# A change to a kernel

A Trainium2 kernel in Tile. Each change is traced through the code before it is run; then its result is given, and at the end why.

## The inputs

From the reference program:

~~~python
D_MODEL = 2048
BATCH = 1
SEQ = 512
DEPTH = 2
D_FOURIER = D_MODEL // 2
FOURIER_GROUPS = 8
FOURIER_GROUP_DIM = D_FOURIER // FOURIER_GROUPS
V_HEAD_DIM = 128
D_ATTN = D_MODEL // 2
N_HEADS = D_ATTN // V_HEAD_DIM
QK_NOPE_DIM = 128
QK_ROPE_DIM = 64
QK_HEAD_DIM = QK_NOPE_DIM + QK_ROPE_DIM
Q_LORA_RANK = D_MODEL // 4
KV_LORA_RANK = D_MODEL // 8
D_MIX = D_FOURIER + D_ATTN
IN_SPLITS = (D_FOURIER, D_FOURIER, Q_LORA_RANK, KV_LORA_RANK, QK_ROPE_DIM, D_ATTN)
D_IN = sum(IN_SPLITS)
ROPE_THETA = 10000.0
Q_BLOCK = 128
NORM_EPS = 1e-6
DEEPNORM_ALPHA = (2 * DEPTH) ** 0.25
DEEPNORM_BETA = (8 * DEPTH) ** -0.25
kernel_name = "hybrid_fnet_mla_deepnorm_adaln"
_drawn_inputs = setup_inputs
def setup_inputs(seed: int = 0) -> dict:
    key = jax.random.key(seed)
    ks = jax.random.split(key, 16)
    f32 = jnp.float32
    x = jax.random.normal(ks[0], (BATCH, SEQ, D_MODEL), f32)
    c = jax.random.normal(ks[1], (BATCH, D_MODEL), f32)
    offs = jax.random.randint(ks[2], (BATCH, 1), 0, SEQ, dtype=jnp.int32)
    positions = (jnp.arange(SEQ, dtype=jnp.int32)[None, :] + offs).astype(jnp.int32)
    w_ada = jax.random.normal(ks[3], (DEPTH, D_MODEL, 3 * D_MODEL), f32) * D_MODEL ** -0.5
    b_ada = 0.02 * jax.random.normal(ks[4], (DEPTH, 3 * D_MODEL), f32)
    w_in = jax.random.normal(ks[5], (DEPTH, D_MODEL, D_IN), f32) * D_MODEL ** -0.5
    q_norm = 1.0 + 0.02 * jax.random.normal(ks[6], (DEPTH, Q_LORA_RANK), f32)
    w_q_b = jax.random.normal(ks[7], (DEPTH, Q_LORA_RANK, N_HEADS * QK_HEAD_DIM), f32) * Q_LORA_RANK ** -0.5
    kv_norm = 1.0 + 0.02 * jax.random.normal(ks[8], (DEPTH, KV_LORA_RANK), f32)
    w_kv_b = jax.random.normal(ks[9], (DEPTH, KV_LORA_RANK, N_HEADS * (QK_NOPE_DIM + V_HEAD_DIM)), f32) * KV_LORA_RANK ** -0.5
    w_fmix = jax.random.normal(ks[10], (DEPTH, FOURIER_GROUPS, FOURIER_GROUP_DIM, FOURIER_GROUP_DIM), f32) * FOURIER_GROUP_DIM ** -0.5
    w_out = jax.random.normal(ks[11], (DEPTH, D_MIX, D_MODEL), f32) * (D_MIX ** -0.5 * DEEPNORM_BETA)
    ln_g = 1.0 + 0.02 * jax.random.normal(ks[12], (DEPTH, D_MODEL), f32)
    ln_b = 0.02 * jax.random.normal(ks[13], (DEPTH, D_MODEL), f32)
    return {"x": x, "c": c, "positions": positions, "w_ada": w_ada, "b_ada": b_ada,
            "w_in": w_in, "q_norm": q_norm, "w_q_b": w_q_b, "kv_norm": kv_norm,
            "w_kv_b": w_kv_b, "w_fmix": w_fmix, "w_out": w_out, "ln_g": ln_g, "ln_b": ln_b}
def setup_inputs(seed=0):
    import zlib
    import numpy as np
    out = dict(_drawn_inputs(seed))
    spreads = {}
    factors = {'b_ada': 7.037, 'q_norm': 8.0, 'w_q_b': 4.681, 'kv_norm': 8.0}
    for name, (base, spread) in spreads.items():
        noise = np.random.default_rng([zlib.crc32(name.encode()), seed]).standard_normal(out[name].shape)
        drawn = base * np.exp(spread * noise) if base else spread * noise
        out[name] = __import__('jax').numpy.asarray(drawn.astype(out[name].dtype))
    for name, factor in factors.items():
        out[name] = (out[name] * factor).astype(out[name].dtype)
    return out
~~~

## The kernel

This version passes the check below. Parts that the changes do not touch are left out, as marked.

~~~python
import math
from contextlib import ExitStack
import concourse.bass as bass
import concourse.tile as tile
from concourse import mybir
from concourse.masks import make_identity
from concourse._compat import with_exitstack
F32 = mybir.dt.float32
F32R = mybir.dt.float32r
I32 = mybir.dt.int32
AF = mybir.ActivationFunctionType
ALU = mybir.AluOpType
AX = mybir.AxisListType
PSUM = bass.MemoryType.PSUM
DRAM = bass.MemoryType.DRAM
P = 128
S = 512
D = 2048
NT = S // P
NK = D // P
H = 8
G = 8
DEPTH = 2
DIN = 3904
U0, Z0, CQ0, CKV0, ZA0 = 0, 1024, 2048, 2560, 2880
EPS = 1e-6
ALPHA = (2 * DEPTH) ** 0.25
SCALE = 1.0 / math.sqrt(192)
TWO_PI = 2.0 * math.pi
# ... lines 30 to 32 left out
MAGIC = 12582912.0
class Unit:
    def __init__(self, load, conv):
        self.load_fn, self.conv_fn = load, conv
        self.raw = self.out = None
    def load(self):
        if self.raw is None:
            self.raw = self.load_fn()
    def conv(self):
        if self.out is None:
            self.load()
            self.out = self.conv_fn(self.raw)
class Stream:
    def __init__(self, ahead_raw, ahead):
        self.units, self.ar, self.ac, self.pos = [], ahead_raw, ahead, 0
        self.limit = None
    def ahead(self, raw, conv):
        self.ar, self.ac = raw, conv
    def add(self, u):
        self.units.append(u)
    def next(self):
        self.start(1)
        self.pos += 1
        return self.units[self.pos - 1].out
    def start(self, extra=0):
        i, n = self.pos, len(self.units) if self.limit is None else self.limit
        for j in range(i, min(n, i + extra + self.ac)):
            self.units[j].conv()
        for j in range(i, min(n, i + extra + self.ar)):
            self.units[j].load()
@with_exitstack
def trunk_kernel(ctx: ExitStack, tc: tile.TileContext, x, c, positions, w_ada, b_ada, w_in, q_norm,
                 w_q_b, kv_norm, w_kv_b, w_fmix, w_out, ln_g, ln_b, dft, chan, invf, odds, out):
    nc = tc.nc
    SZ = [1, 2, 3, 4, 6]
    LEADS = [0.5, 0.6, 0.7, 0.5, 0.5]
    ZP, ZL, AP, CP, G0, G1 = 0.3, 0.5, 1.2, 2.3, 0.8, 1.6
    DL0, DLY = 2, 3
    KO = 2
    NE, HA = 5, 2
    ROWS, LR = [0, 2, 1, 3], 600
    FW, UAH, UA0, YS = 2, 6, 4, 4
    XE, RN0, PL, WL = 8, 2, 1, 2
    V, A, GP, PE, SP = nc.vector, nc.scalar, nc.gpsimd, nc.tensor, nc.sync
    const = ctx.enter_context(tc.tile_pool(name="const", bufs=1))
    wrp = ctx.enter_context(tc.tile_pool(name="wrp", bufs=3))
    acp = ctx.enter_context(tc.tile_pool(name="acp", bufs=2))
    bp = ctx.enter_context(tc.tile_pool(name="bp", bufs=35))
    adp = ctx.enter_context(tc.tile_pool(name="adp", bufs=6))
    t2p = ctx.enter_context(tc.tile_pool(name="t2p", bufs=9))
    smp = ctx.enter_context(tc.tile_pool(name="smp", bufs=4))
    psa = ctx.enter_context(tc.tile_pool(name="psa", bufs=4, space=PSUM))
    psm = ctx.enter_context(tc.tile_pool(name="psm", bufs=4, space=PSUM))
    drp = ctx.enter_context(tc.tile_pool(name="drp", bufs=1, space=DRAM))
    uid = [0]
    def nm(s):
        uid[0] += 1
        return f"{s}{uid[0]}"
    def big(shape, dt=F32R):
        return bp.tile(shape, dt, tag="b", name=nm("b"))
    def wraw(shape):
        return wrp.tile(shape, F32, tag="wr", name=nm("wr"))
    def t2(shape, dt=F32):
        return t2p.tile(shape, dt, tag="t2", name=nm("t2"))
    def sm(n, tag):
        return smp.tile([P, n], F32, tag=tag, name=nm(tag), bufs=4 if tag in ('mx', 'ssum') else 2)
    def pa():
        return psa.tile([P, 512], F32, tag="pa", name=nm("pa"))
    def pm():
        return psm.tile([P, 512], F32, tag="pm", name=nm("pm"))
    def f(ap):
        return ap.bitcast(F32)
    def split(hi, lo, src):
        A.copy(hi, src)
        V.tensor_tensor(lo, src, f(hi), op=ALU.subtract)
    def mm3(o, lh, ll, rh, rl, first, last):
        PE.matmul(o, lh, rh, start=first, stop=False)
        PE.matmul(o, lh, rl, start=False, stop=False)
        PE.matmul(o, ll, rh, start=False, stop=last)
    ct = const.tile([P, NK], F32, name="ct")
    vec = t2([108, P])
    posi = const.tile([P, NT], I32, name="posi")
    invt = const.tile([P, 32], F32, name="invt")
# ... lines 116 to 122 left out
    for tb in range(NT):
        t = [big([P, 1024], F32) for _ in range(2)]
        for j in range(2):
            SP.dma_start(t[j], x[0, tb * P:(tb + 1) * P, j * 1024:(j + 1) * 1024])
            if small:
                SP.dma_start(*small.pop(0))
        xt.append(t)
    ident = const.tile([P, P], F32, name="ident")
    make_identity(nc, ident)
    odd = const.tile([1, 258], F32R, name="odd")
    GP.dma_start(odd, odds)
    identr = const.tile([P, P], F32R, name="identr")
    V.tensor_copy(identr, ident)
    mhalf = const.tile([P, 4], F32, name="mhalf")
    V.memset(mhalf, -0.5)
    cact = const.tile([P, NK], F32, name="cact")
    A.activation(cact, ct, AF.Silu)
    def rsqrt_eps(dst, src, n, tag, mul=1.0):
        t = sm(n, tag + "_v")
        V.tensor_scalar(t, src, mul, EPS, op0=ALU.mult, op1=ALU.add)
        GP.tensor_tensor(dst, t, mhalf[:, :n], op=ALU.pow)
    pv = pm()
    PE.transpose(out=pv[:, :108], in_=vec, identity=ident[:108, :108])
    vecT = const.tile([P, 108], F32, name="vecT")
    V.tensor_copy(vecT, pv[:, :108])
    for l in range(DEPTH):
        V.tensor_scalar(vecT[:, 48 * l + 16:48 * l + 32], vecT[:, 48 * l + 16:48 * l + 32], 1.0, None, op0=ALU.add)
    xs = drp.tile([S, D], F32, name="xs")
    szd = drp.tile([2 * H, P, S], F32, name="szd")
    gated = drp.tile([DEPTH, D], F32, name="gated")
    modT = [const.tile([P, 48], F32, name=f"modT{l}") for l in range(DEPTH)]
    def ada_load(l, r, nr, pieces):
        w, o = sum(n for _, n in pieces), 0
        if l == 0 and pieces[0][0] < SZ[0] * P:
            t = big([P, nr, w], F32)
        else:
            t = adp.tile([P, nr, w], F32, tag="ada", name=nm("ada"))
        for c0, n in pieces:
            (GP if l == 1 and c0 >= 32 * P else SP).dma_start(t[:, :, o:o + n],
                         w_ada[l].rearrange("(p r) c -> p r c", p=P)[:, r:r + nr, c0:c0 + n])
            o += n
        return t
    def ada_finish(l, red, c0, n, parts):
        m, b = (t.rearrange("p (a k) -> p a k", k=16)[:, c0 // 16:c0 // 16 + parts, c0 % 16:c0 % 16 + n]
                for t in (modT[l], vecT[:, 48 * l:48 * l + 48]))
        V.tensor_tensor(m, red.rearrange("p (a k) -> p a k", a=parts), b, op=ALU.add)
    def ada_tiles(l, pieces):
        nr = 1024 // sum(n for _, n in pieces)
        t = []
        for r0 in range(0, NK, nr):
            if r0 == 12:
                st.units[0].load()
            t.append(ada_load(l, r0, nr, pieces))
        return t
    late, gates_done = [], []
    def ada(l, pieces, cols, tiles=None):
# ... lines 179 to 181 left out
        acc = acp.tile([P, 1024], F32, tag="acc", name=nm("acc"))[:, :two * w].rearrange("p (a n) -> p a n", a=two)
        for r0 in range(0, NK, nr):
            t = tiles[r0 // nr] if tiles else ada_load(l, r0, nr, pieces)
            for r in range(r0, r0 + nr):
# ... lines 186 to 213 left out
        yield
    def finish_late(steps=None):
        for e in list(late):
            if steps is not None:
                e[0] -= steps
            if steps is None or e[0] <= 0:
                late.remove(e)
                e[1]()
    def pairs(k0, nk):
        return [(k, min(2, k0 + nk - k)) for k in range(k0, k0 + nk, 2)]
    STEPS = [(sum(SZ[:i]), n) for i, n in enumerate(SZ)]
    def first_blocks(k, nk):
        return ([(k * P, nk * P), (D + k * P, nk * P)],
                (k, nk, 2))
    def chunks(nk):
        return [min(4, nk - i) for i in range(0, nk, 4)]
    def background():
        for k0, nk in STEPS[1:]:
            for n in chunks(nk):
                yield from ada(0, *first_blocks(k0, n))
                k0 += n
        for l, lo, hi in ((0, 32, 48), (1, 0, 32), (1, 32, 48)):
            for c0 in range(lo, hi, 8):
                if (l, c0) == (1, 32):
                    yield True
                yield from ada(l, [(c0 * P, 1024)], (c0, 8, 1))
    bg = background()
    stop = [False]
    credit = [0.0]
    def bg_step(n):
        finish_late(1)
        credit[0] += n
        while credit[0] >= 0.999:
            credit[0] -= 1.0
            if not stop[0]:
                stop[0] = next(bg, False)
    def ln_stats(stats, tag):
        mv = sm(2, tag + "_mv")
        V.bn_aggr(mv, stats)
        rstd = sm(1, tag + "_rstd")
        rsqrt_eps(rstd, mv[:, 1:2], 1, tag)
        return mv, rstd
    def bns():
        return smp.tile([P, 4, 6], F32, tag="bns", name=nm("bns"))
    def normalise(t, sums=None):
        nmr, nmean = sm(1, 'nmr'), sm(1, 'nmean')
        if sums is not None:
            acc, rstd = sm(2, 'lnacc'), sm(1, 'ln_rstd')
            def junk():
                return adp.tile([P, 1024], F32, tag="ada", name=nm("junk"))
# ... lines 264 to 275 left out
        V.tensor_tensor(nmr, nmean, rstd, op=ALU.mult)
        for j in range(2):
            A.activation(t[j], t[j], AF.Identity, scale=rstd, bias=nmr)
    def transposed(xh, k):
        ps = pm()
        for tb in range(NT):
            PE.transpose(out=ps[:, tb * P:(tb + 1) * P],
                         in_=xh[tb][k // 8][:, (k % 8) * P:(k % 8) * P + P], identity=ident)
        return ps
    def make_h(l, src, k):
        t = t2([P, S])
        A.activation(t, src, AF.Identity, scale=modT[l][:, 16 + k:17 + k], bias=modT[l][:, k:k + 1])
        hk = big([P, 2, S])
        split(hk[:, 0], hk[:, 1], t)
        return hk
    for tb in range(NT):
        normalise(xt[tb])
    def dense(src, row0, col0, n, nr=2):
        def load():
            t = wraw([P, nr, n])
            SP.dma_start(t, src[row0:row0 + nr * P, col0:col0 + n].rearrange("(r p) c -> p r c", p=P))
            return t
        def conv(t):
            h, l = big([P, nr, n]), big([P, nr, n])
            split(h, l, t)
            return h, l
        return Unit(load, conv)
    orow = const.tile([P, NK], F32, name="orow")
    xacc = [None]
    def fold_unit(src, k, act=None):
        def load():
            t = wraw([P, 1024])
            SP.dma_start(t, src[k * P:(k + 1) * P, U0:U0 + 1024])
            return t
        def conv(t):
            if act is not None:
                h[k] = act(k)
            w, hi, lo = big([P, 1024], F32), big([P, 1024]), big([P, 1024])
            c = t.rearrange("p (g c) -> p g c", c=P)
            e = w[:, 0:512].rearrange("p (g c) -> p g c", c=64)
            V.tensor_tensor(e[:, :, 1:64], c[:, :, 1:64], c[:, :, 127:64:-1], op=ALU.add)
            V.tensor_tensor(w[:, 520:1024].rearrange("p (g c) -> p g c", c=63), c[:, :, 1:64], c[:, :, 127:64:-1],
                            op=ALU.subtract)
            A.copy(e[:, :, 0], c[:, :, 0])
            A.copy(w[:, 512:520], c[:, :, 64])
            split(hi, lo, w)
            r = orow[:, k:k + 1]
            if k == 0:
                xacc[0] = acp.tile([P, 1024], F32, tag="acc", name=nm("xacc"))
                V.tensor_scalar(xacc[0][:, :520], w[:, :520], r, None, op0=ALU.mult)
            else:
                V.scalar_tensor_tensor(out=xacc[0][:, :520], in0=w[:, :520], scalar=r, in1=xacc[0][:, :520],
                                       op0=ALU.mult, op1=ALU.add)
            return hi, lo
        return Unit(load, conv)
    def gcol(l, i):
        return vecT[:, 96 + 4 * l + i:97 + 4 * l + i]
    def kcol(l, i):
        return vecT[:, 104 + 2 * l + i:105 + 2 * l + i]
    def scaled(hi, lo, src, g):
        A.activation(hi, src, AF.Copy, scale=g)
        V.scalar_tensor_tensor(out=lo, in0=src, scalar=g, in1=f(hi), op0=ALU.mult, op1=ALU.subtract)
    def wq_unit(l, h0, nh, off, n):
        def load():
            t = wraw([P, 4, nh, n])
            for k in range(4):
                SP.dma_start(t[:, k], w_q_b[l, k * P:(k + 1) * P, :].rearrange(
                    "p (h c) -> p h c", c=192)[:, h0:h0 + nh, off:off + n])
            return t.rearrange("p k h c -> p k (h c)")
        def conv(t):
            s = [big([P, 2, 2, nh * n]) for _ in range(2)]
            for k in range(4):
                scaled(s[k // 2][:, 0, k % 2], s[k // 2][:, 1, k % 2], t[:, k], gcol(l, k))
            return lambda a, k: s[k // 2][:, a, k % 2]
        return Unit(load, conv)
    def wkv_unit(l, h0):
        def load():
            t = wraw([P, 2, 512])
            SP.dma_start(t, w_kv_b[l, :, h0 * 256:h0 * 256 + 512].rearrange("(k p) c -> p k c", p=P))
            return t
        def conv(t):
            s = [big([P, 2, 512]) for _ in range(2)]
            for k in range(2):
                scaled(s[k][:, 0], s[k][:, 1], t[:, k], kcol(l, k))
            return lambda a, k: s[k][:, a].rearrange("p (h s c) -> p h s c", h=2, s=2)
        return Unit(load, conv)
    st = Stream(4, 2)
    ends = []
    CQ, CKV = (CQ0, 512), (CKV0, 320)
    ZF = [(Z0, 512), (Z0 + 512, 512)]
    ZA = [(ZA0, 512), (ZA0 + 512, 512)]
    FIRST = [CQ, CKV] + ZF + ZA
    LAST = [CQ, CKV] + ZA + ZF
    def add_groups(src, groups):
        for c0, n in groups:
            for k2 in range(8):
                st.add(dense(src, k2 * 256, c0, n))
    for l in range(DEPTH):
        if l == 0:
            for k0, nk in STEPS:
                for g in FIRST if k0 + nk < NK else LAST:
                    for k, n in pairs(k0, nk):
                        st.add(dense(w_in[l], k * P, *g, n))
            for k in range(NK):
                st.add(fold_unit(w_in[l], k, lambda k: first_eo(k)))
            for k in range(2):
                st.add(wq_unit(l, 4 * k, 4, 128, 64))
        else:
            add_groups(w_in[l], [ZA[0], ZF[0]])
            for k in range(NK):
                st.add(fold_unit(w_in[l], k))
            add_groups(w_in[l], [ZF[1], CQ, CKV])
            for k2 in range(8):
                if k2 in (0, 4):
                    st.add(wq_unit(l, k2, 4, 128, 64))
                st.add(dense(w_in[l], k2 * 256, *ZA[1]))
        for h0 in range(0, H, 2):
            st.add(wkv_unit(l, h0))
            st.add(wq_unit(l, h0, 2, 0, 128))
        add_groups(w_out[l], [(c0, 512) for c0 in range(0, D, 512)])
        ends.append(len(st.units))
    def tm_half(banks, w, act, k0, n, first, last, tbs=range(NT)):
        wh, wl = w
        nr = wh.shape[1]
        for tb in tbs:
            ts = slice(tb * P, (tb + 1) * P)
            for i in range(nr):
                a = act[k0 + i]
                mm3(banks[tb][:, :n], a[:, 0, ts], a[:, 1, ts], wh[:, i], wl[:, i],
                    first and i == 0, last and i == nr - 1)
    def fm_half(banks, w, act, k0, first, last):
        wh, wl = w
        nr = wh.shape[1]
        for j in range(4):
            js = slice(j * P, (j + 1) * P)
            for i in range(nr):
                a = act[k0 + i]
                mm3(banks[j], wh[:, i, js], wl[:, i, js], a[:, 0], a[:, 1],
                    first and i == 0, last and i == nr - 1)
    def folded_constants(l):
        def keep(shape, dt=F32R):
            n[0] += 1
            if n[0] <= (6 if l else 4):
                return adp.tile(shape, dt, tag="ada", name=nm("fc"))
            return big(shape, dt)
        n = [0]
        cw, nq, dt = [[None, None], [None, None]], [], []
        cc = big([P, 2, P], F32)
        GP.dma_start(cc, chan.rearrange("a p c -> p a c"))
        wf = big([P, G, P], F32)
        SP.dma_start(wf, w_fmix[l].rearrange("g m d -> m g d"))
        for hf in range(2):
            for a in range(3):
                lhs = big([P, P], F32)
                if a < 2:
                    for d in range(2):
                        V.tensor_copy(lhs[:, d * 64:d * 64 + 64], cc[:, a, 0:64])
                else:
                    V.tensor_copy(lhs, cc[:, 0, 64:65].broadcast_to([P, P]))
                ps = pm()
                PE.matmul(ps, lhs, wf[:, hf * 4:hf * 4 + 4].rearrange("p g d -> p (g d)"), start=True, stop=True)
                t = keep([P, 2, 512])
                if a < 2:
                    GP.memset(f(t), 0.0)
                    for d in range(2):
                        rs = slice(d * 64, d * 64 + 64)
                        o, i = (x.rearrange("p (g e c) -> p g e c", e=2, c=P)[:, :, d] for x in (t[rs, 0], ps[rs]))
                        A.copy(o, i)
                        V.tensor_tensor(t[rs, 1].rearrange("p (g e c) -> p g e c", e=2, c=P)[:, :, d], i, f(o),
                                        op=ALU.subtract)
                    cw[a][hf] = t
                else:
                    for g in range(4):
                        cs, m = slice(g * P, g * P + P), ident[:, 120 + hf * 4 + g:121 + hf * 4 + g]
                        scaled(t[:, 0, cs], t[:, 1, cs], ps[:, cs], m)
                    nq.append(t)
        for k in range(2):
            t = keep([P, 2, S])
            for a in range(2):
                GP.dma_start(t[:, a], dft[a, k * P:(k + 1) * P, :])
            dt.append(t)
        return cw, nq, dt
    def rotary_tables():
        posf = const.tile([P, NT], F32, name="posf")
        V.tensor_copy(posf, posi)
        sin_t = const.tile([P, NT, 32], F32, name="sin_t")
        cos_t = const.tile([P, NT, 32], F32, name="cos_t")
# ... lines 463 to 467 left out
        V.tensor_scalar(turns, turns, MAGIC, None, op0=ALU.subtract)
# ... lines 469 to 473 left out
        V.tensor_tensor(cos_t, cos_t, cos_t, op=ALU.mult)
# ... lines 475 to 477 left out
    def make_xT(k0, k1):
        for k in range(k0, k1, 2):
            if k0 == 0:
                t = adp.tile([P, 2, S], F32, tag="ada", name=nm("xT"))
            else:
                t = big([P, 2, S], F32)
            for i in range(2):
                A.copy(t[:, i], transposed(xt, k + i))
            xT.append(t)
    pieces0, cols0 = first_blocks(0, SZ[0])
    make_xT(0, 2)
    tiles0 = ada_tiles(0, pieces0)
    st.units[0].conv()
    st.units[1].load()
    make_xT(2, XE)
    for _ in ada(0, pieces0, cols0, tiles0):
        pass
    st.units[1].conv()
    finish_late()
    h = [None] * NK
    for k in range(SZ[0]):
        h[k] = make_h(0, xT[k // 2][:, k % 2], k)
    st.start()
    make_xT(XE, NK)
    def first_eo(k):
        t, v = t2([P, S]), t2([P, S])
        A.activation(t, xT[k // 2][:, k % 2], AF.Identity, scale=modT[0][:, 16 + k:17 + k], bias=modT[0][:, k:k + 1])
        V.tensor_tensor(v[:, 0:256], t[:, 0:256], t[:, 256:512], op=ALU.add)
        V.tensor_tensor(v[:, 256:512], t[:, 0:256], t[:, 256:512], op=ALU.subtract)
        A.copy(orow[:, k:k + 1], v[:, 256:257])
        hk = big([P, 2, S])
        split(hk[:, 0], hk[:, 1], v)
        return hk
    def pair_h(p, k):
        ps = pm()
        t, v = t2([P, 2, 2, P]), t2([P, 2, 2, P])
        for i in range(2):
# ... lines 515 to 533 left out
    cw = dt = xh = None
    hold = [None]
    early = []
    for l in range(DEPTH):
        sums = {}
        def tm_group(g, work=lambda: None, ada=0):
            banks = [pa() for _ in range(NT)]
            for k2 in range(8):
                tm_half(banks, st.next(), h, k2 * 2, g[1], k2 == 0, k2 == 7)
                bg_step(ada)
                if k2 < 7:
                    work()
            return banks
        def first_group():
            banks = [pa() for _ in range(4)]
            def part(w, k0, p, last):
                wh, wl = w
                for j in range(4):
                    js = slice(j * P, (j + 1) * P)
                    o = banks[j].rearrange("p (x b t) -> p x b t", x=2, b=2)[:, :, p]
                    for i in range(2):
                        ah, al = (h[k0 + i][:, a].rearrange("p (x b t) -> p x b t", x=2, b=2)[:, :, p]
                                  for a in range(2))
                        mm3(o, wh[:, i, js], wl[:, i, js], ah, al, p == 0 and k0 + i == 0, last and i == 1)
            for k2 in range(NE):
                part(early[k2], k2 * 2, 0, False)
# ... lines 560 to 565 left out
            for k2 in range(NE, 8):
                fm_half(banks, st.next(), h, k2 * 2, False, k2 == 7)
            return banks
        def fm_group(work=lambda: None, ada=0):
            banks = [pa() for _ in range(4)]
            for k2 in range(8):
                fm_half(banks, st.next(), h, k2 * 2, k2 == 0, k2 == 7)
                bg_step(ada)
                if k2 < 7:
                    work()
            return banks
        yf = []
        def u_pass():
            e, o, b = [pa(), pa()], [pa(), pa()], [pm(), pm()]
            for k in range(NK):
                wh, wl = st.next()
                for p in range(2):
                    es, os_ = slice(p * P, p * P + P), slice(256 + p * P, 256 + p * P + P)
                    for bank, ts, cs in ((e[p], es, slice(256, 520)), (b[p], es, slice(0, 256)),
                                         (o[p], os_, slice(520, 1024))):
                        mm3(bank[:, :cs.stop - cs.start], h[k][:, 0, ts], h[k][:, 1, ts], wh[:, cs], wl[:, cs],
                            k == 0, k == NK - 1)
            un = big([P, 2, 2, 2, P])
            GP.memset(f(un), 0.0)
            ue, uo = [], []
            for p in range(2):
                t = big([P, 2, 512])
                split(t[:, 0, 256:512], t[:, 1, 256:512], e[p][:, 0:256])
                split(un[:, 0, p, 0, 120:128], un[:, 0, p, 1, 120:128], e[p][:, 256:264])
                ue.append(t)
            for p in range(2):
                t = big([P, 2, 8, 64])
                split(t[:, 0, :, 1:64], t[:, 1, :, 1:64], o[p][:, :504].rearrange("p (g c) -> p g c", c=63))
                for a in range(2):
                    V.memset(f(t[:, a, :, 0]), 0.0)
                uo.append(t.rearrange("p a g c -> p a (g c)"))
            for p in range(2):
                split(ue[p][:, 0, 0:256], ue[p][:, 1, 0:256], b[p][:, 0:256])
            onesr = t2([P, P], F32R)
            V.memset(f(onesr), 1.0)
            xa = big([P, 1024])
            xl = big([P, 1024])
            split(xa[:, :520], xl[:, :520], xacc[0][:, :520])
            xr = big([1, 2, 512])
            for c0, c1 in ((0, 256), (256, 520)):
                ps = pm()
                PE.matmul(ps[:, :c1 - c0], onesr, xa[:, c0:c1], start=True, stop=False)
                PE.matmul(ps[:, :c1 - c0], onesr, xl[:, c0:c1], start=False, stop=True)
                split(xr[0:1, 0, c0:c0 + 256], xr[0:1, 1, c0:c0 + 256], ps[0:1, 0:256])
                if c1 == 520:
                    split(un[0:1, 1, 0, 0, 120:128], un[0:1, 1, 0, 1, 120:128], ps[0:1, 256:264])
            return ue, uo, un, xr
        def fourier_folded(u):
            ue, uo, un, xr = u
            def cosines(dst, kk, rr, n):
                ps = pm()
                for k in range(2):
                    mm3(ps[:, 0:258], kk[k][0], kk[k][1], dt[k][:, 0, 0:258], dt[k][:, 1, 0:258], k == 0, False)
                for a in range(2):
                    PE.matmul(ps[:, 0:258], rr[a], odd, start=False, stop=a == 1)
                split(dst[:, 0, 0:n], dst[:, 1, 0:n], ps[:, 0:n])
            an = big([P, 2, S])
            cosines(an, [(un[:, 0, k, 0], un[:, 0, k, 1]) for k in range(2)], [un[0:1, 1, 0, a] for a in range(2)], 258)
            yield
            for b in range(4):
                bs = slice(b * P, b * P + P)
                at = big([P, 2, S])
                cosines(at, [(ue[k][:, 0, bs], ue[k][:, 1, bs]) for k in range(2)], [xr[0:1, a, bs] for a in range(2)], 257)
                ps = pm()
                for k in range(2):
                    mm3(ps[:, 0:256], uo[k][:, 0, bs], uo[k][:, 1, bs], dt[k][:, 0, 256:512], dt[k][:, 1, 256:512],
                        k == 0, k == 1)
                split(at[:, 0, 257:512], at[:, 1, 257:512], ps[:, 1:256])
                yield
                yf.append(big([P, 2, S], F32))
                for i in range(2):
                    g = 2 * b + i
                    y = yf[-1][:, i]
                    gs = slice((g % 4) * P, (g % 4) * P + P)
                    c, s_, n = cw[0][g // 4], cw[1][g // 4], nq[g // 4]
                    pp, pq = pm(), pm()
                    mm3(pp[:, 0:258], c[:, 0, gs], c[:, 1, gs], at[:, 0, 0:258], at[:, 1, 0:258], True, False)
                    mm3(pp[:, 0:258], n[:, 0, gs], n[:, 1, gs], an[:, 0, 0:258], an[:, 1, 0:258], False, True)
                    mm3(pq[:, 0:256], s_[:, 0, gs], s_[:, 1, gs], at[:, 0, 256:512], at[:, 1, 256:512], True, True)
                    ev = t2([P, 258])
                    A.copy(ev, pp[:, 0:258])
                    V.tensor_tensor(y[:, 1:256], ev[:, 1:256], pq[:, 1:256], op=ALU.subtract)
                    V.tensor_tensor(y[:, 257:512], ev[:, 1:256], pq[:, 1:256], op=ALU.add)
                    V.tensor_copy(y[:, 0:257:256], ev[:, 0:257:256])
                    yield
        def gates():
            for j in range(8):
                sz = t2([P, S])
                SP.dma_start(sz, szd[H + j])
                yj = yf[j // 2][:, j % 2]
                V.tensor_tensor(yj, yj, sz, op=ALU.mult)
                yield
        def unfolded(banks, dst):
            for j in range(4):
                t, z = t2([P, S]), t2([P, S])
                A.copy(t, banks[j])
                V.tensor_tensor(z[:, 0:256], t[:, 0:256], t[:, 256:512], op=ALU.add)
                V.tensor_tensor(z[:, 256:512], t[:, 0:256], t[:, 256:512], op=ALU.subtract)
                A.activation(z, z, AF.Silu, scale=0.5)
                SP.dma_start(szd[dst + j], z)
        def runner(gen, n=1):
            def run():
                for _ in range(n):
                    next(gen, None)
            return run
        def drain(gen):
            for _ in gen:
                pass
        def latent(src, n, nt):
            if l == 0 and nt == 320:
                p = src
            elif l == 0:
                t = [big([P, 2, nt], F32) for _ in range(2)]
                p = [t[tb // 2][:, tb % 2] for tb in range(NT)]
                for tb in range(NT):
                    A.copy(p[tb], src[tb])
            else:
                t = [big([P, 2, nt], F32) for _ in range(2)]
                p = [t[tb % 2][:, tb // 2] for tb in range(NT)]
                for tb in range(2):
                    b = t2([P, S])
                    A.copy(b[:, :nt], src[tb + 2][:, :nt])
                    V.tensor_tensor(p[tb], src[tb][:, :nt], b[:, :nt], op=ALU.add)
                    V.tensor_tensor(p[tb + 2], src[tb][:, :nt], b[:, :nt], op=ALU.subtract)
            half = 0.5 if l else 1.0
            ssq = sm(4, 'ssq')
            for tb in range(NT):
                junk = t2([P, 512])
                A.activation(junk[:, :n], p[tb][:, :n], AF.Square, accum_out=ssq[:, tb:tb + 1])
            rstd = sm(4, 'rrstd')
            rsqrt_eps(rstd, ssq, 4, 'rms', half * half / n)
            for tb in range(NT):
                V.tensor_scalar(p[tb][:, :n], p[tb][:, :n], rstd[:, tb:tb + 1], half, op0=ALU.mult, op1=ALU.mult)
            return p
        def to_feat(p, k):
            ps = pm()
            for tb in range(NT):
                PE.transpose(out=ps[:, tb * P:(tb + 1) * P], in_=p[tb][:, k * P:(k + 1) * P], identity=ident)
            t = big([P, 2, S])
            split(t[:, 0], t[:, 1], ps)
            return t
        def rotary_key(p):
            kr = t2([P, NT, 64])
            krt = t2([P, NT, 32])
            for tb in range(NT):
                x1, x2 = p[tb][:, 256:288], p[tb][:, 288:320]
                V.tensor_tensor(kr[:, tb, 0:32], x1, cos_t[:, tb], op=ALU.mult)
                V.tensor_tensor(krt[:, tb], x2, sin_t[:, tb], op=ALU.mult)
                V.tensor_tensor(kr[:, tb, 0:32], kr[:, tb, 0:32], krt[:, tb], op=ALU.subtract)
                V.tensor_tensor(kr[:, tb, 32:64], x2, cos_t[:, tb], op=ALU.mult)
                V.tensor_tensor(krt[:, tb], x1, sin_t[:, tb], op=ALU.mult)
                V.tensor_tensor(kr[:, tb, 32:64], kr[:, tb, 32:64], krt[:, tb], op=ALU.add)
            kb = big([P, 2, NT, 2, 64])
            if l == 0:
                split(kb[:, 0, :, 0], kb[:, 1, :, 0], kr)
            else:
                scaled(kb[:, 0, :, 0], kb[:, 1, :, 0], kr, 0.5)
            for a in range(2):
                V.tensor_copy(kb[:, a, :, 1], f(kb[:, a, :, 0]))
            return kb
        def transposed_key(kb):
            t = big([P, 2, S])
            for a in range(2):
                ps = pm()
                for tb in range(NT):
                    PE.transpose(out=ps[:, tb * P:(tb + 1) * P].bitcast(F32R),
                                 in_=kb[:, a, tb].rearrange("p d c -> p (d c)"), identity=identr)
                A.copy(t[:, a], ps)
            return t
        cq, ckv, krs = [], [], []
        def latent_q(src):
            p = latent(src, 512, 512)
            yield
            cq.extend(to_feat(p, k) for k in range(4))
        def latent_kv(src):
            p = latent(src, 256, 320)
            kb = rotary_key(p)
            yield
            ckv.extend(to_feat(p, k) for k in range(2))
            yield
            krs.append(transposed_key(kb))
        y = []
        qrs, vs, qs, ks = {}, {}, {}, {}
        def rotary_queries(n):
            pending = []
            for i, (hh, tb) in enumerate((hh, tb) for hh in range(0, H, 4) for tb in range(NT)):
                if i > 0 and i % n == 0:
                    yield
                    while pending:
                        pending.pop(0)()
                if tb == 0:
                    wr = st.next()
                    qr = [big([P, 2, S]) for _ in range(2)]
                    for j in range(4):
                        qrs[hh + j] = qr[j // 2][:, j % 2]
                ts = slice(tb * P, (tb + 1) * P)
                ps = pm()
                for k in range(4):
                    mm3(ps[:, 0:256], cq[k][:, 0, ts], cq[k][:, 1, ts], wr(0, k), wr(1, k), k == 0, k == 3)
                pr = ps[:, 0:256].rearrange("p (h c) -> p h c", c=64)
                cb = cos_t[:, tb:tb + 1].broadcast_to([P, 4, 32])
                sb = sin_t[:, tb:tb + 1].broadcast_to([P, 4, 32])
                qs_ = t2([P, 4, 64])
                qt = t2([P, 4, 32])
                V.tensor_tensor(qs_[:, :, 0:32], pr[:, :, 0:32], cb, op=ALU.mult)
                V.tensor_tensor(qt, pr[:, :, 32:64], sb, op=ALU.mult)
                V.tensor_tensor(qs_[:, :, 0:32], qs_[:, :, 0:32], qt, op=ALU.subtract)
                V.tensor_tensor(qs_[:, :, 32:64], pr[:, :, 32:64], cb, op=ALU.mult)
                V.tensor_tensor(qt, pr[:, :, 0:32], sb, op=ALU.mult)
                V.tensor_tensor(qs_[:, :, 32:64], qs_[:, :, 32:64], qt, op=ALU.add)
                qb = t2([P, 4, 2, 64], F32R)
                scaled(qb[:, :, 0], qb[:, :, 1], qs_, SCALE)
                def transposes(qb=qb, qr=qr, ts=ts):
                    pt = pm()
                    for j in range(4):
                        PE.transpose(out=pt[:, j * P:(j + 1) * P].bitcast(F32R),
                                     in_=qb[:, j].rearrange("p a c -> p (a c)"), identity=identr)
                    for j in range(2):
                        A.copy(qr[j][:, :, ts], pt[:, j * 256:j * 256 + 256].rearrange("p (h t) -> p h t", h=2))
                pending.append(transposes)
            yield
            while pending:
                pending.pop(0)()
# ... lines 794 to 824 left out
        def scores(hd, qh):
# ... lines 826 to 841 left out
            return es
        def probs_T(es):
            pts = []
            for kp in range(2):
# ... lines 846 to 856 left out
        def weighted(hd, qh, pts):
            if qh == 0:
                sz = t2([P, S])
                SP.dma_start(sz, szd[hd])
                pys[hd] = (pm(), sz)
            py, sz = pys[hd]
            for kb in range(NT):
                v, t = vs[hd, kb], pts[kb // 2]
                mm3(py[:, qh * 256:qh * 256 + 256], v[:, 0], v[:, 1], t[:, 0, kb % 2], t[:, 1, kb % 2],
                    kb == 0, kb == 3)
            if qh == 1:
                yg = t2([P, S])
                V.tensor_tensor(yg, py, sz, op=ALU.mult)
                t = big([P, 2, S])
                split(t[:, 0], t[:, 1], yg)
                y.append(t)
        def spill(zg, zs):
            for j in range(4):
                SP.dma_start(szd[zg * 4 + j], zs[j])
        if l == 0:
            for step, (k0, nk) in enumerate(STEPS):
                final = k0 + nk == NK
                if step > 0:
                    finish_late()
                for k in range(k0, k0 + nk) if step else ():
                    h[k] = make_h(0, xT[k // 2][:, k % 2], k)
                left = [0 if final else float(sum(NK // (1024 // (256 * n)) for n in chunks(STEPS[step + 1][1])))]
                pace = left[0] / (6.0 * len(pairs(k0, nk)) * LEADS[step])
                def k_group(g, banks, work=lambda: None):
                    n = g[1]
                    k00, k01 = (0, NK) if g == CQ else (k0, k0 + nk)
                    for k, nr in pairs(k0, nk):
                        w = st.next()
                        p_ = min(pace, left[0])
                        left[0] -= p_
                        bg_step(p_ if p_ > 0 else 0 if g == LAST[-1] and final else ZL if final else ZP)
                        if g in ZF or g in ZA:
                            fm_half(banks, w, h, k, k == k00, k + nr == k01)
                        else:
                            tm_half(banks, w, h, k, n, k == k00, k + nr == k01)
                        work()
                    if g == CQ:
                        return banks
                    if k0 == 0:
                        sums[g] = [big([P, 2, n], F32) for _ in range(2)]
                    s_ = [sums[g][tb // 2][:, tb % 2] for tb in range(NT)]
                    for tb in range(NT):
                        if k0 == 0:
                            A.copy(s_[tb], banks[tb][:, :n])
                        else:
                            V.tensor_tensor(s_[tb], s_[tb], banks[tb][:, :n], op=ALU.add)
                    return s_
                if step == 0:
                    keep = [pa() for _ in range(NT)]
                if not final:
                    for i, g in enumerate(FIRST):
                        k_group(g, keep if g == CQ else [pm() for _ in range(NT)])
                        if step == 0 and i == 3:
                            cos_t, sin_t = rotary_tables()
                    continue
                def pas():
                    return [pa() for _ in range(NT)]
                lq = latent_q(k_group(CQ, keep))
                next(lq)
                lkv = latent_kv(k_group(CKV, pas(), runner(lq)))
                next(lkv)
                for i, (g, dst) in enumerate(zip(LAST[2:], (0, 1, 2, 3))):
                    if i == 3:
                        finish_late()
                        st.ahead(4, UA0)
                    zs = k_group(g, pas(), runner(lkv) if i == 0 else lambda: None)
                    for j in range(4):
                        A.activation(zs[j], zs[j], AF.Silu)
                    spill(dst, zs)
                drain(lkv)
                cw, nq, dt = folded_constants(0)
                u = u_pass()
                st.ahead(4, 2)
                fb, rq = fourier_folded(u), rotary_queries(1)
                for i in range(8):
                    next(fb, None)
                    next(rq, None)
                    next(fb, None)
                drain(fb)
                gt = gates()
        else:
            unfolded(first_group(), 0)
            st.ahead(4, UAH)
            with tc.issue_after(hold[0]):
                banks = fm_group(ada=G0)
            unfolded(banks, H)
            cw, nq, dt = folded_constants(1)
            st.ahead(4, 2)
            fb = fourier_folded(u_pass())
            unfolded(fm_group(runner(fb, FW)), H + 4)
            drain(fb)
            gt = gates()
            lq = latent_q(tm_group(CQ, runner(gt)))
            drain(gt)
            next(lq)
            lkv = latent_kv(tm_group(CKV, runner(lq), G1))
            next(lkv)
            rq = rotary_queries(1)
            def last():
                next(lkv, None)
                next(rq, None)
            next(rq)
            unfolded(fm_group(last, G1), 4)
            drain(lkv)
        project(0)
        drain(rq)
        todo = [(hd, qh) for hd in range(H) for qh in range(2)]
        es, pts = {}, {}
        for i in range(len(todo) + WL):
            if i < len(todo):
                hd, qh = todo[i]
                if l == 0:
                    bg_step(AP)
                es[i] = scores(hd, qh)
                if qh == 1 and hd % 2 == 0 and hd + 2 < H:
                    project(hd + 2)
            if 0 <= i - PL < len(todo):
                pts[i - PL] = probs_T(es.pop(i - PL))
            next(gt, None)
            next(gt, None)
            if YS <= i < YS + 4:
# ... lines 983 to 988 left out
        st.limit = ends[l]
        rt = [[None, None] for _ in range(NT)]
        stats = [bns() for _ in range(NT)]
        lgb = {}
        def residual(g, tb, bank, gb):
            r = rt[tb][g // 2][:, (g % 2) * 512:(g % 2) * 512 + 512]
            V.tensor_tensor(bank, bank, gb, op=ALU.mult)
            V.scalar_tensor_tensor(out=r, in0=r, scalar=ALPHA, in1=bank, op0=ALU.mult, op1=ALU.add)
            V.bn_stats(stats[tb][:, g], r)
# ... lines 998 to 1015 left out
        for g in range(4):
# ... lines 1017 to 1040 left out
            else:
# ... lines 1042 to 1049 left out
                for i, src in enumerate((ln_g, ln_b)):
                    lgb[i] = [adp.tile([P, 1024], F32, tag='ada', name=nm('lgb')) for _ in range(2)]
# ... lines 1052 to 1070 left out
_INS = ['x', 'c', 'positions', 'w_ada', 'b_ada', 'w_in', 'q_norm', 'w_q_b', 'kv_norm', 'w_kv_b',
        'w_fmix', 'w_out', 'ln_g', 'ln_b']
_OUTS = [((1, 512, 2048), 'float32')]
# ... lines 1074 to 1084 left out
    chan = (np.stack([np.cos(b), np.sin(b)]) / 256.0).astype(np.float32)
# ... lines 1086 to 1088 left out
def kernel(**inputs):
# ... lines 1090 to 1102 left out
    for name, a in given.items():
        arrays[f"in_{name}_dram"] = a
        args.append(nc.dram_tensor(f"in_{name}_dram", a.shape, _mybir.dt.from_np(a.dtype), kind="ExternalInput").ap())
    for i, (shape, dtype) in enumerate(_OUTS):
        dt = _mybir.dt.from_np(_np.dtype(dtype))
        args.append(nc.dram_tensor(f"out_{i}_dram", shape, dt, kind="ExternalOutput").ap())
# ... lines 1109 to 1116 left out
~~~

## The check

Each version is built for the chip and then run in the instruction-level simulator with its race detector on. The run must end, and the outputs must be finite and agree with the reference within bounds. A version can fail by a data race, a semaphore race, a deadlock, NaN or inf, wrong values, a read of memory that it has not written, or a refusal by the build. The simulator fills memory that was never written with NaN and refuses most reads of bytes that still belong to an earlier tile. Tile gives a tile its slot at its first write; tiles of one tag take their slots in the order in which the code first writes them, while other ready work may be reordered; a deadlock over slots is found when the kernel is built. The race detector takes semaphore waits and drains, with what follows from them, as order. Queue order serves between TensorE's matmuls and transposes, except in the row-tile case below; on another engine it does not order a compute instruction's write after an earlier compute instruction's read, whatever the distance. It also counts as data races, when nothing orders them, two engines on one PSUM bank and 32-partition quadrant, reads included; two matmuls from different row tiles of one tiling mode into one bank and quadrant; and two Pool instructions in which different Q7 cores both read or both write the same 16 partitions, the cores being counted from each operand's start partition. A wait on an engine's compute instruction covers its earlier compute instructions. Most reads of SBUF or PSUM bytes last written under another tensor's name are refused, padding included.

## Change 1, to the kernel above

~~~diff
--- before.py
+++ after.py
@@ -66,12 +66,13 @@
     nc = tc.nc
     SZ = [1, 2, 3, 4, 6]
     LEADS = [0.5, 0.6, 0.7, 0.5, 0.5]
-    ZP, ZL, AP, CP, G0, G1 = 0.3, 0.5, 1.2, 2.3, 0.8, 1.6
+    ZP, ZL, AP, CP, G0, G1 = 0.0, 1.6, 1.4, 2.4, 0.8, 1.6
     DL0, DLY = 2, 3
     KO = 2
     NE, HA = 5, 2
     ROWS, LR = [0, 2, 1, 3], 600
-    FW, UAH, UA0, YS = 2, 6, 4, 4
+    FW, UAH, UA0, YS = 2, 6, 3, 4
+    UPAT = [0, 1, 1, 2, 1, 1, 2, 2, 1, 2, 1, 2]
     XE, RN0, PL, WL = 8, 2, 1, 2
     V, A, GP, PE, SP = nc.vector, nc.scalar, nc.gpsimd, nc.tensor, nc.sync
     const = ctx.enter_context(tc.tile_pool(name="const", bufs=1))
@@ -149,6 +150,7 @@
         V.tensor_scalar(vecT[:, 48 * l + 16:48 * l + 32], vecT[:, 48 * l + 16:48 * l + 32], 1.0, None, op0=ALU.add)
     xs = drp.tile([S, D], F32, name="xs")
     szd = drp.tile([2 * H, P, S], F32, name="szd")
+    lat = drp.tile([2 * NT, P, 512], F32, name="lat")
     gated = drp.tile([DEPTH, D], F32, name="gated")
     modT = [const.tile([P, 48], F32, name=f"modT{l}") for l in range(DEPTH)]
     def ada_load(l, r, nr, pieces):
@@ -309,7 +311,7 @@
             return t
         def conv(t):
             if act is not None:
-                h[k] = act(k)
+                he[k] = act(k)
             w, hi, lo = big([P, 1024], F32), big([P, 1024]), big([P, 1024])
             c = t.rearrange("p (g c) -> p g c", c=P)
             e = w[:, 0:512].rearrange("p (g c) -> p g c", c=64)
@@ -373,11 +375,15 @@
     for l in range(DEPTH):
         if l == 0:
             for k0, nk in STEPS:
-                for g in FIRST if k0 + nk < NK else LAST:
+                last, m, ku = k0 + nk == NK, 0, 0
+                for g in LAST if last else FIRST:
                     for k, n in pairs(k0, nk):
                         st.add(dense(w_in[l], k * P, *g, n))
-            for k in range(NK):
-                st.add(fold_unit(w_in[l], k, lambda k: first_eo(k)))
+                        if last and g in ZA + ZF:
+                            for _ in range(UPAT[m]):
+                                st.add(fold_unit(w_in[l], ku, lambda k: first_eo(k)))
+                                ku += 1
+                            m += 1
             for k in range(2):
                 st.add(wq_unit(l, 4 * k, 4, 128, 64))
         else:
@@ -412,7 +418,13 @@
                 a = act[k0 + i]
                 mm3(banks[j], wh[:, i, js], wl[:, i, js], a[:, 0], a[:, 1],
                     first and i == 0, last and i == nr - 1)
-    def folded_constants(l):
+    def constants_raw(l):
+        cc = big([P, 2, P], F32)
+        GP.dma_start(cc, chan.rearrange("a p c -> p a c"))
+        wf = big([P, G, P], F32)
+        SP.dma_start(wf, w_fmix[l].rearrange("g m d -> m g d"))
+        return cc, wf
+    def folded_constants(l, raw=None):
         def keep(shape, dt=F32R):
             n[0] += 1
             if n[0] <= (6 if l else 4):
@@ -420,10 +432,7 @@
             return big(shape, dt)
         n = [0]
         cw, nq, dt = [[None, None], [None, None]], [], []
-        cc = big([P, 2, P], F32)
-        GP.dma_start(cc, chan.rearrange("a p c -> p a c"))
-        wf = big([P, G, P], F32)
-        SP.dma_start(wf, w_fmix[l].rearrange("g m d -> m g d"))
+        cc, wf = raw or constants_raw(l)
         for hf in range(2):
             for a in range(3):
                 lhs = big([P, P], F32)
@@ -494,7 +503,7 @@
         pass
     st.units[1].conv()
     finish_late()
-    h = [None] * NK
+    h, he = [None] * NK, [None] * NK
     for k in range(SZ[0]):
         h[k] = make_h(0, xT[k // 2][:, k % 2], k)
     st.start()
@@ -575,32 +584,37 @@
                     work()
             return banks
         yf = []
-        def u_pass():
-            e, o, b = [pa(), pa()], [pa(), pa()], [pm(), pm()]
-            for k in range(NK):
-                wh, wl = st.next()
-                for p in range(2):
-                    es, os_ = slice(p * P, p * P + P), slice(256 + p * P, 256 + p * P + P)
-                    for bank, ts, cs in ((e[p], es, slice(256, 520)), (b[p], es, slice(0, 256)),
-                                         (o[p], os_, slice(520, 1024))):
-                        mm3(bank[:, :cs.stop - cs.start], h[k][:, 0, ts], h[k][:, 1, ts], wh[:, cs], wl[:, cs],
-                            k == 0, k == NK - 1)
+        def u_start():
+            return [[pm(), pm()] for _ in range(2)]
+        def u_step(banks, k):
+            wh, wl = st.next()
+            hk = (h if l else he)[k]
+            for p in range(2):
+                for x in range(2):
+                    ts = slice(256 * x + p * P, 256 * x + p * P + P)
+                    n = 252 if x else 260
+                    for b in range(2):
+                        cs = slice(520 * x + b * n, 520 * x + b * n + n)
+                        mm3(banks[p][b][:, 260 * x:260 * x + n], hk[:, 0, ts], hk[:, 1, ts], wh[:, cs], wl[:, cs],
+                            k == 0 and x == 0, k == NK - 1 and x == 1)
+        def u_finish(banks):
             un = big([P, 2, 2, 2, P])
             GP.memset(f(un), 0.0)
             ue, uo = [], []
             for p in range(2):
+                a, b = banks[p]
                 t = big([P, 2, 512])
-                split(t[:, 0, 256:512], t[:, 1, 256:512], e[p][:, 0:256])
-                split(un[:, 0, p, 0, 120:128], un[:, 0, p, 1, 120:128], e[p][:, 256:264])
+                split(t[:, 0, 0:260], t[:, 1, 0:260], a[:, 0:260])
+                split(t[:, 0, 260:512], t[:, 1, 260:512], b[:, 0:252])
+                split(un[:, 0, p, 0, 120:128], un[:, 0, p, 1, 120:128], b[:, 252:260])
                 ue.append(t)
-            for p in range(2):
                 t = big([P, 2, 8, 64])
-                split(t[:, 0, :, 1:64], t[:, 1, :, 1:64], o[p][:, :504].rearrange("p (g c) -> p g c", c=63))
-                for a in range(2):
-                    V.memset(f(t[:, a, :, 0]), 0.0)
+                for i, ps in enumerate((a, b)):
+                    gs = slice(4 * i, 4 * i + 4)
+                    split(t[:, 0, gs, 1:64], t[:, 1, gs, 1:64], ps[:, 260:512].rearrange("p (g c) -> p g c", c=63))
+                for x in range(2):
+                    GP.memset(f(t[:, x, :, 0]), 0.0)
                 uo.append(t.rearrange("p a g c -> p a (g c)"))
-            for p in range(2):
-                split(ue[p][:, 0, 0:256], ue[p][:, 1, 0:256], b[p][:, 0:256])
             onesr = t2([P, P], F32R)
             V.memset(f(onesr), 1.0)
             xa = big([P, 1024])
@@ -738,12 +752,29 @@
                 A.copy(t[:, a], ps)
             return t
         cq, ckv, krs = [], [], []
+        def stash(p, i, n):
+            for tb in range(NT):
+                SP.dma_start(lat[i * NT + tb, :, :n], p[tb][:, :n])
+        def unstash(i, n):
+            t = [big([P, 2, n], F32) for _ in range(2)]
+            p = [t[tb // 2][:, tb % 2] for tb in range(NT)]
+            for tb in range(NT):
+                SP.dma_start(p[tb], lat[i * NT + tb, :, :n])
+            return p
         def latent_q(src):
             p = latent(src, 512, 512)
+            if l == 0:
+                stash(p, 0, 512)
+                yield
+                p = unstash(0, 512)
             yield
             cq.extend(to_feat(p, k) for k in range(4))
         def latent_kv(src):
             p = latent(src, 256, 320)
+            if l == 0:
+                stash(p, 1, 320)
+                yield
+                p = unstash(1, 320)
             kb = rotary_key(p)
             yield
             ckv.extend(to_feat(p, k) for k in range(2))
@@ -889,7 +920,7 @@
                         w = st.next()
                         p_ = min(pace, left[0])
                         left[0] -= p_
-                        bg_step(p_ if p_ > 0 else 0 if g == LAST[-1] and final else ZL if final else ZP)
+                        bg_step(p_ if p_ > 0 else ZP if not final else ZL if g in (CQ, CKV) else 0)
                         if g in ZF or g in ZA:
                             fm_half(banks, w, h, k, k == k00, k + nr == k01)
                         else:
@@ -918,20 +949,32 @@
                     return [pa() for _ in range(NT)]
                 lq = latent_q(k_group(CQ, keep))
                 next(lq)
-                lkv = latent_kv(k_group(CKV, pas(), runner(lq)))
+                lkv = latent_kv(k_group(CKV, pas()))
                 next(lkv)
+                finish_late()
+                st.ahead(4, UA0)
+                ub, ku, todo_u = None, 0, iter(UPAT)
+                def u_steps():
+                    nonlocal ub, ku
+                    for _ in range(next(todo_u)):
+                        if ub is None:
+                            ub = u_start()
+                        u_step(ub, ku)
+                        ku += 1
                 for i, (g, dst) in enumerate(zip(LAST[2:], (0, 1, 2, 3))):
                     if i == 3:
-                        finish_late()
-                        st.ahead(4, UA0)
-                    zs = k_group(g, pas(), runner(lkv) if i == 0 else lambda: None)
+                        next(lq)
+                        next(lkv)
+                        raw = constants_raw(0)
+                    zs = k_group(g, pas(), u_steps)
                     for j in range(4):
                         A.activation(zs[j], zs[j], AF.Silu)
                     spill(dst, zs)
+                st.ahead(4, 2)
+                u = u_finish(ub)
+                cw, nq, dt = folded_constants(0, raw)
+                drain(lq)
                 drain(lkv)
-                cw, nq, dt = folded_constants(0)
-                u = u_pass()
-                st.ahead(4, 2)
                 fb, rq = fourier_folded(u), rotary_queries(1)
                 for i in range(8):
                     next(fb, None)
@@ -947,7 +990,10 @@
             unfolded(banks, H)
             cw, nq, dt = folded_constants(1)
             st.ahead(4, 2)
-            fb = fourier_folded(u_pass())
+            ub = u_start()
+            for k in range(NK):
+                u_step(ub, k)
+            fb = fourier_folded(u_finish(ub))
             unfolded(fm_group(runner(fb, FW)), H + 4)
             drain(fb)
             gt = gates()
~~~

### Trace

1. Hunks in order.
 - Constants: `ZP` 0.0, `ZL` 1.6, `AP` 1.4, `CP` 2.4, `UA0` 3, and the new list `UPAT`.
 - New DRAM tile `lat` [8,128,512].
 - The fold conversion stores into `he[k]`; `he` is created beside `h`.
 - Layer 0's fold units are spread through the last step's ZA/ZF units.
 - `constants_raw` is split out of `folded_constants` (tag `b`, two tiles).
 - `u_pass` becomes `u_start`, `u_step` and `u_finish`. Four `pm` banks replace four `pa` and two `pm`.
 - `stash` and `unstash` move the latents through `lat`.
 - The `bg_step` amounts, the order of the final step and layer 1's call change.

2. Stream order. `UPAT` sums 0+1+1+2+1+1+2+2+1+2+1+2 = 16 = NK. The stream adds one dense unit and then `UPAT[m]` folds, for 4 groups of 3 pairs (`pairs(10, 6)` gives 3).
 The consumer takes `w = st.next()`, runs `fm_half`, then `work()` takes `next(todo_u)` folds. `zip(LAST[2:], ...)` is ZA then ZF, the order of `g in LAST`.
 First trip: no fold. Second: fold 0. Twelfth: folds 14 and 15. Producer and consumer agree, and the `wq_unit` entries follow.

3. Does a fold overwrite an `h` still in use? Its conversion now writes `he[k]`, while `fm_half` reads `h[10..15]`. `u_step` picks `(h if l else he)[k]`; layer 1 passes no `act` and reads `h`. `he` exists before any fold converts: the two units converted earlier are dense. `nonlocal ub, ku` names locals of `trunk_kernel`, so Python accepts it. Closed.

4. PSUM accumulation in `u_step`. Bank `[p][b]` takes x=0 in columns 0:260 (bytes 0 to 1040) and x=1 in 260:512 (to 2048). At k=0, x=0 the first matmul has start, which clears the bits of the whole bank, as the Trainium skill's PSUM page states; x=1 then has start false on clear bits and overwrites disjoint columns. For k=1..15 both add.
 Does the missing stop on x=0 matter? The same page says `last_mm` has no observable effect, and the bank's last matmul (k=15, x=1) carries it. All writes use the full array, so no row tiles differ.

5. Columns. The moving slices start at 0, 260, 520 and 772 and end at 260, 520, 772 and 1024. Even part: a[0:260] goes to `ue` 0:260, b[0:252] to 260:512, and b[252:260] is columns 512:520 into `un`. Odd part: 252 = 4·63, groups 0–3 and 4–7. `uo` column 0 is written by `GP.memset` on SBUF, which Pool may access, over all 128 partitions. Every byte read later is written.

6. All four `pm` slots are held from the second ZA0 pair to `u_finish`. Is another `pm()` met in between?
 `first_eo` uses `t2` and `big` only. `next(lq)` at i==3 runs `unstash`; `next(lkv)` runs `unstash` and `rotary_key`; neither takes `pm`. `constants_raw` is DMA. Group banks come from `pas()`.
 `bg_step(0)` remains, with its `finish_late(1)`. `finish_late()` ran just before, so `late` is empty; the final step gave 6·1.6 = 9.6, leaving a fraction under 0.999, so `next(bg)` is not called. `to_feat` and `transposed_key`, which need `pm`, wait for the drains after `u_finish`. In `u_finish`, the ones product's `pm()` follows every split out of `ub`. No cycle.

7. Is background work still complete on time with `ZP` 0? `left` holds 8, 16, 16 and 24 for steps 0 to 3, each spent fully within its step.
 The old step 0 spent 8 + 2·0.3 = 8.6, hence 8 advances, and that sufficed for step 1. Later steps formerly had up to 3.9 credits extra, so the exact count now matters. The body of `ada` is partly left out; its printed end is a single `yield` after the loop. Step 0 shows 8 advances queue a chunk counted as 8, which agrees with `left` being exact. The 0.999 threshold absorbs rounding.
 Gates: 9.6 + 16·1.4 = 32.0 against two chunks of 16; the old total was about 30.6, so they are earlier. The residue here is unseen.

8. `acc` has two slots. `xacc` is first written by fold 0's conversion. At CKV's last `next`, depth 2 reaches only the second ZA0 dense unit, before fold 0. The gate chunk, 9 steps in, holds one `acc`, `xacc` the other; no new `acc` starts before `u_finish` reads `xacc`. It closes.

9. Tag `b`, 35 slots. At ZA0: `h[10..15]` 6, `xT` 7 (its first tile is in `adp`), sums of four groups 8, total 21.
 `st.ahead(4, 3)` converts four units: a dense holds 2, a fold holds `he`, hi, lo = 3, plus a temporary `w`. The worst window, three folds and a dense, is 11 + 1 = 12. 33 fits, and `xT` tiles shrink as folds go on.
 At i==3: h 6, sums 2, `xT` about 2, unstash 4, `kb` 1, raw 2, stream 12: 29.
 In `u_finish`: unstash 4, `kb` 1, raw 2, stream wq 4 and wkv 2, new 8: 21. `folded_constants` adds at most 5 after `xa` and `xl` go, and `drain(lq)` adds 4 beside the unstashed tiles. It fits.

10. `wrp` has 3 slots: with (4, 3) one unconverted raw remains per `start`, with (4, 2) two. `adp`: `xT[0]` is released after fold 1's `first_eo`, well before `keep` takes four slots.

11. `lat`: rows 0–3 get 512 columns, rows 4–7 get 320, and the reads use the same rows and widths. The Trainium skill's DMA page says DMAs on one queue are not ordered, so this needs a completion wait. `lat` is a pool tile written and read through its own name, as `szd` is, so Tile records the dependency and emits that wait. `latent` scales only the first 256 columns of CKV; columns 256:320 are stashed unscaled, as `rotary_key` read them before.
 Generator counts: lq is latent+stash, unstash, features; lkv is latent+stash, unstash+key, ckv, krs. The two explicit `next` calls and the drains cover them, and `cq` is full before `rotary_queries`.

12. Layer 1: `u_start`, sixteen `u_step`, `u_finish`, with no background call inside, so no `pm` request arises meanwhile. `unfolded(banks, H)` reads `pa`.

13. Weighing. No printed line gives a fault. The riskiest new access is `u_step` holding all four `pm` banks across four groups; it closes on `else 0` in `bg_step` and the `finish_late()` ahead of it. The remaining doubt is the hidden yield count of `ada` under `ZP` 0. The forecast is that the version should pass.

Verdict before the run: it passes the check (chance of passing: 83 in 100).

### Result

The version passed the check. It also gave the right result on a Trainium2 chip.

## Why change 1 passed

A near version deadlocked:

~~~text
DeadlockException: Deadlock detected!
Tile wr618_3235 (needed by I-3236, InstDMACopy from kernel.py::310) is waiting for a slot of tag 'wr' of pool 'wrp' (bufs=3); all of that tag's slots are held by wr572_2991, wr608_3160, wr615_3205.
Tile pm583_3079 (needed by I-3080, InstMatmult from kernel.py::442) is waiting for a slot of tag 'pm' of pool 'psm' (bufs=4); all of that tag's slots are held by pm463_2276, pm464_2277, pm465_2278, pm466_2279.
If the tiles on a line above must be live at the same time, raise bufs= for their tag or give some of them another tag.
  line 1150, in kernel: with _tile.TileContext(nc) as tc:
~~~

From that version to this one (the hunks that bear on the fault; 4 others are left out):

~~~diff
--- before.py
+++ after.py
@@ -419,5 +419,11 @@
                 mm3(banks[j], wh[:, i, js], wl[:, i, js], a[:, 0], a[:, 1],
                     first and i == 0, last and i == nr - 1)
-    def folded_constants(l):
+    def constants_raw(l):
+        cc = big([P, 2, P], F32)
+        GP.dma_start(cc, chan.rearrange("a p c -> p a c"))
+        wf = big([P, G, P], F32)
+        SP.dma_start(wf, w_fmix[l].rearrange("g m d -> m g d"))
+        return cc, wf
+    def folded_constants(l, raw=None):
         def keep(shape, dt=F32R):
             n[0] += 1
@@ -427,8 +433,5 @@
         n = [0]
         cw, nq, dt = [[None, None], [None, None]], [], []
-        cc = big([P, 2, P], F32)
-        GP.dma_start(cc, chan.rearrange("a p c -> p a c"))
-        wf = big([P, G, P], F32)
-        SP.dma_start(wf, w_fmix[l].rearrange("g m d -> m g d"))
+        cc, wf = raw or constants_raw(l)
         for hf in range(2):
             for a in range(3):
@@ -962,5 +966,5 @@
                         next(lq)
                         next(lkv)
-                        cw, nq, dt = folded_constants(0)
+                        raw = constants_raw(0)
                     zs = k_group(g, pas(), u_steps)
                     for j in range(4):
@@ -969,4 +973,5 @@
                 st.ahead(4, 2)
                 u = u_finish(ub)
+                cw, nq, dt = folded_constants(0, raw)
                 drain(lq)
                 drain(lkv)
~~~

The tightest place is tag `pm` in the final step of layer 0. `u_start` takes all four `psm` slots at the second ZA0 pair, and nothing frees them until `u_finish` splits them out after fold 15. Any `pm()` written in between waits on matmuls that come after it.

The near version called `folded_constants(0)` at `i == 3`. By `UPAT` only 11 of 16 folds had then been consumed. Its first product runs `ps = pm()` and `PE.matmul(ps, lhs, ...)`. The message shows this: pm583, needed by matmul I-3080, waits while pm463 to pm466 hold every slot. By the hunk headers, line 442 of the near version is that `PE.matmul`. Tiles of one tag are first written in code order, so the four holders are the `u_start` banks. The `wr` line, a load DMA I-3236 waiting for a slot, is likely the same block felt downstream, because conversions that would free raw tiles do not proceed.

Here `raw = constants_raw(0)` stays at `i == 3` and only issues DMAs into `b` tiles. `cw, nq, dt = folded_constants(0, raw)` stands after `u = u_finish(ub)`, and so do `drain(lq)` and `drain(lkv)`, whose features need `pm`. The rule comes from the code's `bufs=4` and the message: a fifth live `pm` tile cannot get a slot.

The trace in hindsight. The forecast was right. Step 6 decided it: it named the four held `pm` slots, noted that `constants_raw` "is DMA", and put the drains after `u_finish`. It did not name the move of `folded_constants` itself; step 9 only counts that call after `u_finish`. The recounts agree: 16 folds, credits 8, 16, 16 and 24, gate totals 32.0 and 30.6, and `b` peaks of 33, 29 and 21. Step 7 rested on the left-out body of `ada`; the pass settles that the exact credits, with `ZP` at 0.0, suffice for this program. The pass and the chip result also bear out that the `b` tiles of step 9 fit and that the `lat` order of step 11 holds.

To carry over. When a change keeps accumulators holding every slot of a PSUM tag across other work, list each call written between their first matmul and their evacuation, and check that none takes a tile of that tag whose users the remaining matmuls wait for, by data or by the order in which a tag's tiles take their slots.
